# A change to a kernel

A Trainium2 kernel in raw Bass. Each change is traced through the code before it is run; then its result is given, and at the end why.

## The inputs

From the reference program:

~~~python
D_MODEL = 1024
BATCH = 1
SEQ = 256
DEPTH = 2
GRID_W = 64
CTX_LEN = 256
D_MIX = D_MODEL
HEAD_DIM = 64
CONV_CH = D_MIX // 4
CONV_K = 3
ATT_HEADS = D_MIX // 2 // HEAD_DIM
ATT_KV_HEADS = 2
ATT_GROUP = ATT_HEADS // ATT_KV_HEADS
WINDOW = 128
BLOCK = 128
GLA_HEADS = D_MIX // 4 // HEAD_DIM
GLA_DK = HEAD_DIM
GLA_DV = HEAD_DIM
GLA_RANK = 16
GLA_NORMALIZER = 16.0
GLA_CHUNK = 32
D_FF = ((8 * D_MODEL + 3 * 256 - 1) // (3 * 256)) * 256
N_MOD = 6
ROPE_BASE = 10000.0
EPS = 1e-6
COL_SIZES = (CONV_CH, CONV_CH, CONV_CH,
             ATT_HEADS * HEAD_DIM, ATT_KV_HEADS * HEAD_DIM, ATT_KV_HEADS * HEAD_DIM,
             GLA_HEADS * GLA_DK, GLA_HEADS * GLA_DK, GLA_HEADS * GLA_DV, GLA_HEADS * GLA_DV,
             2 * GLA_RANK)
N_IN = sum(COL_SIZES)
COL_SPLITS = tuple(int(v) for v in np.cumsum(COL_SIZES)[:-1])
N_MEM = 256
MLSTM_HEADS = 4
MLSTM_HEAD_DIM = D_MODEL // 16
MLSTM_WIDTH = MLSTM_HEADS * MLSTM_HEAD_DIM
MLSTM_CHUNK = 64
MLSTM_CONV = 4
def setup_inputs(seed=0):
    out = dict(first_inputs(seed))
    for name, value in second_inputs(seed + 1).items():
        if name != "x":
            out[name + "_2"] = value
    return out
def setup_inputs(seed=0):
    import zlib
    import numpy as np
    out = dict(_drawn_inputs(seed))
    spreads = {}
    factors = {'attn_sink': 3.886,
     'gla_norm_g': 3.989,
     'mlstm_b_i_2': 51.435,
     'conf_ln_b_2': 3.094,
     'norm_xattn_w_2': 3.54,
     'norm_final_w_2': 8.481,
     'mlstm_norm_w_2': 3.621}
    for name, (base, spread) in spreads.items():
        noise = np.random.default_rng([zlib.crc32(name.encode()), seed]).standard_normal(out[name].shape)
        drawn = base * np.exp(spread * noise) if base else spread * noise
        out[name] = __import__('jax').numpy.asarray(drawn.astype(out[name].dtype))
    for name, factor in factors.items():
        out[name] = (out[name] * factor).astype(out[name].dtype)
    return out
~~~

## The kernel

This version passes the check below. Parts that the changes do not touch are left out, as marked.

~~~python
from contextlib import ExitStack
import numpy as np
import concourse.bass as bass
from concourse import mybir
F32 = mybir.dt.float32
F32R = mybir.dt.float32r
U8 = mybir.dt.uint8
ALU = mybir.AluOpType
ACT = mybir.ActivationFunctionType
AX = mybir.AxisListType
P = 128
D = 1024
KT = D // P
T = 256
TT = T // P
EPS = 1e-6
DEPTH = 2
FF = 2816
FT = FF // P
# ... lines 20 to 22 left out
SLOTS = 6
SPLITS = 3
AHEAD = 2
FFN_PIECES = FT + 2 * FT // 4
MOD_PIECES = 6 * D // 256
EARLY = 8
NEG = -1.0e30
# ... lines 30 to 34 left out
    for layer in range(DEPTH):
# ... lines 36 to 38 left out
    for layer in range(DEPTH):
# ... lines 40 to 56 left out
IN_SPLITS = 11
FIRST_SPLITS = (IN_SPLITS, 2 * IN_SPLITS + 4 + 2 * FFN_PIECES)
# ... lines 59 to 65 left out
def build(nc, A, y_out):
    with ExitStack() as ctx:
# ... lines 68 to 75 left out
        xT = sb("xT", [P, KT, 2 * T])
        hT = sb("hT", [P, KT, 2 * T])
        h_lo = sb("h_lo", [P, KT, 2 * T], F32R, over="hT")
        mixT = sb("mixT", [P, KT, 2 * T])
        mix_lo = sb("mix_lo", [P, KT, 2 * T], F32R, over="mixT")
        a_hi = sb("a_hi", [P, KT, 2 * T], F32R)
        Z = sb("Z", [P, FT * 2 * T])
# ... lines 83 to 91 left out
        modT = sb("modT", [P, DEPTH, 48, 2])
        a1 = sb("a1", [P, DEPTH, 2, KT, 2])
        c_in = sb("c_in", [P, KT * 2])
        c_mat = sb("c_mat", [P, KT, 32])
        rows_a = sb("rows_a", [P, 16, 256], over="a_hi")
        sc = sb("sc", [P, 96])
# ... lines 98 to 100 left out
        bank = [psum[:, i, :] for i in range(8)]
        Zt = Z[:, :].rearrange("p (f n) -> p f n", n=2 * T)
        hflat = hT[:, :, :].rearrange("p a b -> p (a b)")
        mixflat = mixT[:, :, :].rearrange("p a b -> p (a b)")
        def const(name, lo=0, hi=None):
            a, b = CONST[name]
            return cst[:, a + lo:(b if hi is None else a + hi)]
        def v(name, layer=0, lo=0, hi=None):
            a, b = VEC[name, layer]
            return vec[:, a + lo:(b if hi is None else a + hi)]
        sems, seen = {}, {}
        def sem(name):
            if name not in sems:
                sems[name] = ctx.enter_context(nc.semaphore(name))
            return sems[name]
        def await_next(e, name, n=1):
            k = seen[e.engine, name] = seen.get((e.engine, name), 0) + n
            e.wait_ge(sem(name), k)
        def base(e, name):
            return seen.get((e.engine, name), 0)
        def advance(e, name, n):
            seen[e.engine, name] = base(e, name) + n
        def link(e, ins):
            name = f"own_{str(e.engine).split('.')[-1]}"
            ins.then_inc(sem(name), 1)
            await_next(e, name)
        def phase_end(e):
            me = {nc.tensor.engine: "pe", nc.scalar.engine: "act", nc.vector.engine: "dve"}[e.engine]
            e.drain().then_inc(sem(f"phase_{me}"), 1)
            for other in ("pe", "act", "dve"):
                if other != me:
                    await_next(e, f"phase_{other}")
        n_pieces = A["stream"].shape[0]
        stream = {"n": 0, "s": 0, "release": False}
        splits, wanted = {}, {}
        LOOP = 2 * FFN_PIECES
        def piece_slot(pe, it=0):
            n, s = stream["n"], stream["s"]
            stream["n"] += 1
            stream["s"] += 1
            pe.wait_ge(sem("piece_split"), s + 1 + it * LOOP)
            return ring_hi[:, s % SPLITS, :], ring_lo[:, n % SLOTS, :]
# ... lines 143 to 147 left out
        def split_ahead(e, who, more=1, it=0, upto=None):
            wanted[who] = wanted.get(who, AHEAD) + more
            end = wanted[who] if upto is None else min(wanted[who], upto)
            for s in range(splits.get(who, 0), end):
                n = split_place(s)
                raw, hi, lo = ring[:, n % SLOTS, :], ring_hi[:, s % SPLITS, :], ring_lo[:, n % SLOTS, :]
                if who == "act":
                    e.wait_ge(sem(f"piece_in_{n % SLOTS}"), 16 * (n // SLOTS + 1) + it * (16 * LOOP // SLOTS))
                    if s >= SPLITS:
                        e.wait_ge(sem("piece_used"), split_place(s - SPLITS) + 1 + it * LOOP)
                    e.activation(hi, raw, ACT.Copy).then_inc(sem("piece_rounded"), 1)
                else:
                    e.wait_ge(sem("piece_rounded"), s + 1 + it * LOOP)
                    e.tensor_tensor(lo, raw, hi.bitcast(F32), ALU.subtract).then_inc(sem("piece_split"), 1)
            splits[who] = end
        def mm(pe, *args, last_of=None, **kw):
            ins = pe.matmul(*args, **kw)
            if last_of:
                ins.then_inc(sem(last_of), 1)
            elif stream["release"]:
                ins.then_inc(sem("piece_used"), 1)
                stream["release"] = False
            return ins
        def whose(g, who):
# ... lines 172 to 204 stand in the diff
                    continue
                await_next(e, f"product_in_{me}")
                for ev in evs:
                    if ev[0] == "copy":
                        _, out, scale, a, b = ev
                        src = bank[g % 4][0:rows_, a:b]
# ... lines 211 to 218 left out
                    elif ev[0] == "gated":
                        _, out, gate, count = ev
                        e.wait_ge(sem("product_out_act"), count)
                        ins = e.tensor_tensor(out, bank[g % 4][:, 0:n], gate, ALU.mult)
                    else:
                        _, x, gain, a, b = ev
                        ins = e.scalar_tensor_tensor(x, bank[g % 4][0:rows_, a:b], gain, x, ALU.mult, ALU.add)
                ins.then_inc(sem(f"product_out_{me}"), 1)
                between(g)
        def h(part, k, a, b):
            return (h_lo if part else a_hi)[:, k, a:b]
        def mix(part, k, a, b):
            return (mix_lo if part else a_hi)[:, k, a:b]
        def copy(out, n, scale=1.0):
            return [("copy", out, scale, 0, n)]
        def feature_major(outs, a, b, scale=1.0, rows_=P):
            res = []
            for c, out in enumerate(outs):
                terms = [((lambda w, _, k=k, c=c: w[:, k * 256 + c * P:k * 256 + (c + 1) * P]),
# ... lines 238 to 240 left out
        def token_major(outs, first=0, lo=0, n=256, held="new"):
            res = []
            for i, out in enumerate(outs):
                t0 = (first + i) * P
                wide = 256 if lo == 0 else n
                terms = [((lambda _, p, k=k, t0=t0: h(p, k, t0, t0 + P)),
                          (lambda w, _, k=k: w[:, k * 256 + lo:k * 256 + lo + wide])) for k in range(KT)]
                res.append((terms, P, wide, copy(out, n), held if i == 0 else "same"))
            return res
        def pe_norm(pe, n0, n1):
            for k in range(KT):
# ... lines 252 to 292 stand in the diff
        def dve_split_mix(dve, kts, n):
            for k in range(kts):
                await_next(dve, "mix_rounded")
                dve.tensor_tensor(mix_lo[:, k, 0:n], mixT[:, k, 0:n], a_hi[:, k, 0:n].bitcast(F32),
                                  ALU.subtract).then_inc(sem("mix_split"), 1)
        THREE = ((0, 0), (0, 1), (1, 0))
# ... lines 299 to 320 stand in the diff
                    w = piece_slot(pe, )
                if half == 0:
                    pe.wait_ge(sem("hidden"), run * FT + f + 1)
                for d in range(4):
                    if f == 0 and half == 1:
                        pe.wait_ge(sem("down_added"), run * 8 + d + 1)
                    for i, (wp, ap) in enumerate(THREE):
                        last = f == FT - 1 and i == 2
                        mm(pe, bank[4 + d][:, 0:T], w[wp][:, (q % 4) * 512 + d * P:(q % 4) * 512 + (d + 1) * P],
# ... lines 330 to 339 stand in the diff
                    act.activation(mixT[:, f % 2, 0:T], bank[2 * (f % 2)][:, 0:T], ACT.Silu)\
                       .then_inc(sem("silu"), 1)
# ... lines 342 to 353 stand in the diff
                if f >= 1:
                    dve.wait_ge(sem("hidden_rounded"), run * FT + f)
                    dve.tensor_tensor(hid(f - 1, 1), hid(f - 1, 1, Z), hid(f - 1, 0).bitcast(F32), ALU.subtract)\
# ... lines 357 to 362 stand in the diff
                for q in range(4 * half, 4 * half + 4):
# ... lines 364 to 369 stand in the diff
            return hflat[:, (2 * (i % BUF) + e) * w:(2 * (i % BUF) + e + 1) * w]
# ... lines 371 to 377 left out
        def pe_attention(pe, pairs, between=lambda i: None):
# ... lines 379 to 428 left out
        def act_attention(act, pairs, between=lambda i: None):
# ... lines 430 to 467 left out
        def dve_attention(dve, pairs, between=lambda i: None):
# ... lines 469 to 560 left out
        def act_mod_rows(act, m, first, rows_at):
            act.wait_ge(sem("mod_sums"), m + 1)
            act.activation(rows_at[:, m - first, :], bank[6 + m % 2][:, 0:256], ACT.Copy).then_inc(sem("mod_rows"), 1)
        def pe_mod_columns(pe, first, n, rows_at):
            pe.wait_ge(sem("mod_rows"), first + n)
# ... lines 566 to 608 left out
        def dve_first(dve):
            dve.memset(c_mat[:, :, :], 0.0).then_inc(sem("c_cleared"), 1)
            dve.wait_ge(sem("vectors_in"), 16)
# ... lines 612 to 617 stand in the diff
            if i == len(IN_HEADS[0]) + 1:
# ... lines 619 to 622 left out
        def dve_mod_heads(dve, i):
            if i == len(IN_HEADS[0]) + 2:
                await_next(dve, "mod_columns")
# ... lines 626 to 636 stand in the diff
                if j >= 4:
                    await_next(pe, "rotated_read")
                mm(pe, bank[j % 4][:, 0:T], const("rot"), Zt[:, 6 + j, 0:T], start=True, stop=True,
                   last_of="rotated")
# ... lines 641 to 648 left out
        def dve_rope_conv(dve, layer):
            for j in range(5):
                await_next(dve, "rotated")
                z, t = Zt[:, 6 + j, 0:T], hT[:, j, 0:T]
                dve.tensor_tensor(t, bank[j % 4][:, 0:T], const("sin"), ALU.mult).then_inc(sem("rotated_read"), 1)
# ... lines 654 to 964 left out
        def out_groups(kts, n, gains, per_piece):
            res = []
            for d in range(KT):
                c = d % per_piece
                w_ = per_piece * P
                terms = [((lambda w, _, k=k, c=c: w[:, k * w_ + c * P:k * w_ + (c + 1) * P]),
                          (lambda _, p, k=k: mix(p, k, 0, n))) for k in range(kts)]
                evs = [("resid", xT[:, d, s * T:(s + 1) * T], gains(d, s), s * T, (s + 1) * T) for s in range(n // T)]
                res.append((terms, P, n, evs, "new" if c == 0 else "same"))
            return res
# ... lines 975 to 1006 left out
        B2_WHO = ["act", "act", "dve", "dve"] + 22 * ["act"]
        act_outs = [0, 0]
        def dve_convs(dve, layer):
            spread = len(B2_WHO) - 4
            def step(g):
# ... lines 1012 to 1017 left out
                if g == 3:
                    dve.wait_ge(sem("product_out_dve"), base(dve, "product_in_dve"))
# ... lines 1020 to 1031 left out
                if g >= 10:
# ... lines 1033 to 1039 left out
                    else:
                        ins = dve.scalar_tensor_tensor(z2(c), UP[:, c, j:j + T], w, z2(c), ALU.mult, ALU.add)
                    if j == 3:
                        ins.then_inc(sem("m_conv"), 1)
                    else:
# ... lines 1045 to 1050 stand in the diff
            await_next(pe, "log_f")
            mm(pe, bank[0][:, 0:4], const("tri"), SG[:, 0, 4:8], start=True, stop=True, last_of=None)
            mm(pe, bank[1][:, 0:4], const("ones"), SG[:, 0, 4:8], start=True, stop=False, last_of=None)
            mm(pe, bank[1][:, 0:4], const("tri"), SG[:, 1, 4:8], start=False, stop=True, last_of="f_sums")
            for c in range(2):
                await_next(pe, "ln_squared")
                mm(pe, bank[3][:, 0:T], const("mean"), z2(8 + c), start=c == 0, stop=c == 1,
                   last_of="ln_var" if c == 1 else None)
            phase_end(pe)
        def act_b2_gates_ln(act, layer):
            act_log_sigmoid(act, sc[:, 0:24].rearrange("p (t c) -> p t c", t=2))
            for c in range(2):
# ... lines 1063 to 1070 stand in the diff
            for c in range(2):
                await_next(act, "ln_scaled")
                act.activation(mixT[:, 2 + c, 0:T], z2(6 + c), ACT.Silu, bias=v("ln_b", layer, c, c + 1))
            phase_end(act)
        def dve_b2_gates_ln(dve, layer):
            bias = v("gate_b", layer).unsqueeze(1).to_broadcast([P, 2, 16])
# ... lines 1077 to 1086 left out
            dve.tensor_tensor(z, z, t, ALU.subtract).then_inc(sem("log_f"), 1)
# ... lines 1088 to 1162 left out
        def x_groups(layer):
            g = []
            for j in range(2):
                g += feature_major([z2(2 * j), z2(2 * j + 1)], 0, T, float(P) ** -0.5)
            for j in range(2):
                g += feature_major([z2(4 + 2 * j), z2(5 + 2 * j)], T, 2 * T)
            for j in range(2):
                g += token_major([tok[:, t * 768 + 256 * j:t * 768 + 256 * (j + 1)] for t in range(2)], 2)
            return g
# ... lines 1172 to 1442 left out
        def dve_experts(dve, pre, first):
            n0, w0 = splits["dve"], wanted["dve"]
# ... lines 1445 to 1455 left out
            splits["dve"], wanted["dve"] = n0, w0
        def release_now(pe):
# ... lines 1458 to 1465 stand in the diff
        block = ctx.enter_context(nc.Block())
        @block.sync
        def _(sp):
# ... lines 1469 to 1473 left out
            for n in range(2 * SLOTS):
                if n == 2:
                    sp.dma_start(xT[:, :, 0:T], A["xT"]).then_inc(sem("x_in"), 16)
                    sp.dma_start(xT[:, :, T:2 * T], A["ctxT"]).then_inc(sem("x_in"), 16)
# ... lines 1478 to 1494 left out
            sp.wait_ge(sem("phase_dve"), EXPERT_PHASES)
# ... lines 1496 to 1503 left out
            sp.dma_start(y_out, hT[:, :, 0:T]).then_inc(sem("y_stored"), 16)
            sp.wait_ge(sem("y_stored"), 16)
        @block.tensor
        def _(pe):
            for layer in range(DEPTH):
# ... lines 1509 to 1517 stand in the diff
                phase_end(pe)
                pe_gla_gates(pe, layer)
                pe_gla_levels(pe, layer)
# ... lines 1521 to 1537 stand in the diff
                pe_attention(pe, mlstm_pairs())
                phase_end(pe)
                pe_m_norm(pe, layer)
# ... lines 1541 to 1558 stand in the diff
                    pe_router(pe)
# ... lines 1560 to 1567 left out
        def _(act):
            for layer in range(DEPTH):
# ... lines 1570 to 1577 stand in the diff
                phase_end(act)
                act_gla_gates(act, layer)
                act_gla_levels(act, layer)
# ... lines 1581 to 1600 stand in the diff
                phase_end(act)
                act_m_norm(act, layer)
# ... lines 1603 to 1622 stand in the diff
                    act_router(act)
                    act_experts(act, "e", 0)
                    phase_end(act)
                    with act.If(act.value_load(overflow[0:1, 0:1], min_val=0, max_val=1) > 0):
# ... lines 1627 to 1645 stand in the diff
                phase_end(dve)
                dve_gla_gates(dve, layer)
                dve_gla_levels(dve, layer)
# ... lines 1649 to 1670 stand in the diff
                phase_end(dve)
                dve_m_norm(dve, layer)
# ... lines 1673 to 1692 stand in the diff
# ... lines 1693 to 1695 left out
                    with dve.If(dve.value_load(overflow[0:1, 0:1], min_val=0, max_val=1) > 0):
                        link(dve, dve.tensor_scalar(POS[:, :, :], POS[:, :, :], -float(P), None, ALU.add))
                        dve.memset(place_w[1], 0.0)
# ... lines 1699 to 1715 stand in the diff
    c["ident"] = np.eye(P)
    c["mean"] = np.full((P, P), 1.0 / D)
# ... lines 1718 to 1732 left out
    after = np.where(r[None, :] >= r[:, None], 0.0, NEG)
    upto = np.where(r[None, :] <= r[:, None], 0.0, NEG)
# ... lines 1735 to 1785 left out
        for _ in range(2 if l == 0 else 1):
# ... lines 1787 to 1833 left out
        stream=np.concatenate(pieces, 0), xT=turned(i["x"][0]), ctxT=turned(i["ctx"][0]), memT=turned(i["mem_2"][0]),
# ... lines 1835 to 1844 left out
~~~

## The check

Each version is built for the chip and then run in the instruction-level simulator with its race detector on. The run must end, and the outputs must be finite and agree with the reference within bounds. A version can fail by a data race, a semaphore race, a deadlock, NaN or inf, wrong values, a read of memory that it has not written, or a refusal by the build. The simulator fills memory that was never written with NaN and refuses most reads of bytes that still belong to an earlier tile.

## Change 1, to the kernel above

~~~diff
--- before.py
+++ after.py
@@ -172,33 +172,42 @@
             if isinstance(who, list):
                 return who[g]
             return who or ("act" if g % 2 == 0 else "dve")
-        def pe_products(pe, groups, ready, who=None, between=lambda g: None):
+        def pe_products(pe, groups, ready, who=None, late=None):
             counts = {"act": base(pe, "product_out_act"), "dve": base(pe, "product_out_dve")}
-            ends = []
-            for g, (terms, rows_, n, _, held) in enumerate(groups):
-                if g >= 4:
-                    w, k = ends[g - 4]
-                    pe.wait_ge(sem(f"product_out_{w}"), k)
-                if held == "new":
-                    hi, lo = piece_slot(pe)
-                for k, (stationary, moving) in enumerate(terms):
-                    if g == 0:
-                        await_next(pe, ready)
-                    for i, (w, a) in enumerate(((hi, 0), (hi, 1), (lo, 0))):
-                        last = k == len(terms) - 1 and i == 2
-                        mm(pe, bank[g % 4][:, 0:n], stationary(w, a), moving(w, a), start=k == 0 and i == 0, stop=last,
-                           last_of=f"product_in_{whose(g, who)}" if last else None)
-                if g + 1 == len(groups) or groups[g + 1][4] == "new":
+            ends, weights = [], []
+            front = min(4, len(groups))
+            def term(g, k):
+                terms, rows_, n, _, _ = groups[g]
+                stationary, moving = terms[k]
+                hi, lo = weights[g]
+                for i, (w, a) in enumerate(((hi, 0), (hi, 1), (lo, 0))):
+                    last = k == len(terms) - 1 and i == 2
+                    mm(pe, bank[g % 4][:, 0:n], stationary(w, a), moving(w, a), start=k == 0 and i == 0, stop=last,
+                       last_of=f"product_in_{whose(g, who)}" if last else None)
+                if k == len(terms) - 1 and (g + 1 == len(groups) or groups[g + 1][4] == "new"):
                     stream["release"] = True
+            for g, group in enumerate(groups):
                 w = whose(g, who)
                 counts[w] += 1
                 ends.append((w, counts[w]))
-                between(g)
+                if g >= 4:
+                    pe.wait_ge(sem(f"product_out_{ends[g - 4][0]}"), ends[g - 4][1])
+                weights.append(piece_slot(pe) if group[4] == "new" else weights[-1])
+                if g < front - 1:
+                    continue
+                for k in range(len(group[0])):
+                    if g == front - 1:
+                        await_next(pe, ready)
+                        for first in range(g):
+                            term(first, k)
+                    if late and g == late:
+                        await_next(pe, "late_split")
+                    term(g, k)
             for w, k in counts.items():
                 seen[pe.engine, f"product_out_{w}"] = k
-        def take_products(e, me, groups, who=None, between=lambda g: None, upto=None):
+        def take_products(e, me, groups, who=None, between=lambda g: None, upto=None, begun=False):
             for g, (_, rows_, n, evs, held) in enumerate(groups):
-                if held == "new":
+                if held == "new" and (g or not begun):
                     split_ahead(e, me, upto=upto)
                 if whose(g, who) != me:
                     between(g)
@@ -252,41 +261,87 @@
                 await_next(pe, "squared")
                 mm(pe, bank[0][:, n0:n1], const("mean"), hT[:, k, n0:n1], start=k == 0, stop=k == KT - 1,
                    last_of="mean_square" if k == KT - 1 else None)
+        def pe_mean(pe, b, tiles, n0, n1, last_of="mean_square"):
+            sq = base(pe, "squared")
+            for k in tiles:
+                if k == tiles[0]:
+                    await_next(pe, "squares_summed")
+                else:
+                    pe.wait_ge(sem("squared"), sq + k + 1)
+                mm(pe, bank[b][:, n0:n1], const("mean"), hT[:, k, n0:n1], start=k == tiles[0], stop=k == tiles[-1],
+                   last_of=last_of if k == tiles[-1] else None)
+            advance(pe, "squared", KT)
+        def act_square(act, k, n0, n1, gains=None):
+            ins = act.activation(hT[:, k, n0:n1], xT[:, k, n0:n1], ACT.Square)
+            if gains:
+                ins = act.activation(hT[:, k, T:2 * T], xT[:, k, n0:n1], ACT.Square, scale=gains(k))
+            ins.then_inc(sem("squared"), 1)
         def act_squares(act, n0, n1):
             for k in range(KT):
-                act.activation(hT[:, k, n0:n1], xT[:, k, n0:n1], ACT.Square).then_inc(sem("squared"), 1)
-        def act_norm(act, n0, n1, segments, split=True, squares=True):
-            if squares:
-                act_squares(act, n0, n1)
+                act_square(act, k, n0, n1)
+        def dve_sum_squares(dve, k, n0, n1, last):
+            dve.wait_ge(sem("squared"), base(dve, "squared") + k + 1)
+            ins = dve.tensor_tensor(hT[:, k, n0:n1], hT[:, k - 1, n0:n1], hT[:, k, n0:n1], ALU.add)
+            if last:
+                ins.then_inc(sem("squares_summed"), 1)
+            else:
+                link(dve, ins)
+        def act_square_residual(n):
+            def step(act, g):
+                if g == 0:
+                    act.preload_act_table_set("natural_log")
+                act.wait_ge(sem("product_out_dve"), base(act, "product_out_dve") + g + 1)
+                act_square(act, g, 0, n)
+                if g == KT - 1:
+                    advance(act, "product_out_dve", KT)
+            return step
+        def dve_sum_residual(n):
+            def step(dve, g):
+                if 0 < g < KT - 1:
+                    dve_sum_squares(dve, g, 0, n, g == KT - 2)
+                if g == KT - 1:
+                    advance(dve, "squared", KT)
+            return step
+        def act_rms(act, b, n0, n1):
             await_next(act, "mean_square")
             rs = mixT[:, 0, n0:n1]
-            link(act, act.activation(rs, bank[0][:, n0:n1], ACT.Ln, bias=EPS))
+            link(act, act.activation(rs, bank[b][:, n0:n1], ACT.Ln, bias=EPS))
             act.activation(rs, rs, ACT.Exp, scale=-0.5).then_inc(sem("inverse_rms"), 1)
-            for k in range(KT if split else 0):
+        def act_apply(act, segments):
+            for k in range(KT):
                 await_next(act, "normed")
-                for a, b, gain, shift in segments:
-                    if shift is not None:
-                        ins = act.activation(hT[:, k, a:b], hT[:, k, a:b], ACT.Identity, bias=shift(k))
-                if segments[0][3] is not None:
-                    link(act, ins)
-                act.activation(a_hi[:, k, n0:n1], hT[:, k, n0:n1], ACT.Copy).then_inc(sem("h_rounded"), 1)
-        def dve_norm(dve, n0, n1, segments, split=True):
+                for a, b, gain, shift, rs in segments:
+                    hi, z = a_hi[:, k, a:b], hT[:, k, a:b]
+                    if shift is None:
+                        ins = act.activation(hi, z, ACT.Copy)
+                    else:
+                        ins = act.activation(hi, z, ACT.Identity, bias=shift(k))
+                ins.then_inc(sem("h_rounded"), 1)
+        def dve_apply(dve, segments, ready="h_split"):
             def rest(k):
                 await_next(dve, "h_rounded")
-                dve.tensor_tensor(h_lo[:, k, n0:n1], hT[:, k, n0:n1], a_hi[:, k, n0:n1].bitcast(F32),
-                                  ALU.subtract).then_inc(sem("h_split"), 1)
+                for a, b, gain, shift, rs in segments:
+                    hi, lo, z = a_hi[:, k, a:b].bitcast(F32), h_lo[:, k, a:b], hT[:, k, a:b]
+                    if shift is None:
+                        ins = dve.tensor_tensor(lo, z, hi, ALU.subtract)
+                    else:
+                        ins = dve.scalar_tensor_tensor(lo, z, shift(k), hi, ALU.add, ALU.subtract)
+                ins.then_inc(sem(ready), 1)
+            for k in range(KT):
+                for a, b, gain, shift, rs in segments:
+                    ins = dve.scalar_tensor_tensor(hT[:, k, a:b], xT[:, k, a:b], gain(k), rs, ALU.mult, ALU.mult)
+                ins.then_inc(sem("normed"), 1)
+                if k:
+                    rest(k - 1)
+            rest(KT - 1)
+        def act_last_norm(act):
+            act_squares(act, 0, T)
+            act_rms(act, 0, 0, T)
+        def dve_last_norm(dve):
             await_next(dve, "inverse_rms")
             for k in range(KT):
-                for a, b, gain, shift in segments:
-                    ins = dve.scalar_tensor_tensor(hT[:, k, a:b], xT[:, k, a:b], gain(k), mixT[:, 0, a:b],
-                                                   ALU.mult, ALU.mult)
-                if split:
-                    ins.then_inc(sem("normed"), 1)
-                    if k >= 2:
-                        rest(k - 2)
-            if split:
-                rest(KT - 2)
-                rest(KT - 1)
+                dve.scalar_tensor_tensor(hT[:, k, 0:T], xT[:, k, 0:T], v("final2", 0, k, k + 1), mixT[:, 0, 0:T],
+                                         ALU.mult, ALU.mult)
         def act_split_mix(act, kts, n):
             for k in range(kts):
                 act.activation(a_hi[:, k, 0:n], mixT[:, k, 0:n], ACT.Copy).then_inc(sem("mix_rounded"), 1)
@@ -299,22 +354,27 @@
         def hid(f, part, of=None):
             at = f * 2 * T + part * T
             return (Zr if of is None else of)[:, at:at + T]
-        def pe_ffn(pe, run, off=0, first=False):
-            for f in range(FT):
-                w = piece_slot(pe, )
-                if f >= 2:
-                    pe.wait_ge(sem("hidden_full"), run * FT + f - 1)
+        def pe_ffn(pe, run, off=0, ready="h_split"):
+            def up(w, f, half, k):
+                for i, (wp, ap) in enumerate(THREE):
+                    last = k == KT - 1 and i == 2
+                    mm(pe, bank[2 * (f % 2) + half][:, 0:T], w[wp][:, k * 256 + half * P:k * 256 + (half + 1) * P],
+                       h(ap, k, off, off + T), start=k == 0 and i == 0, stop=last,
+                       last_of="up" if last and half else None)
+                if k == KT - 1 and half:
+                    stream["release"] = True
+            w = [piece_slot(pe), piece_slot(pe)]
+            for k in range(KT):
+                await_next(pe, ready)
+                for f in range(2):
+                    for half in range(2):
+                        up(w[f], f, half, k)
+            for f in range(2, FT):
+                w = piece_slot(pe)
+                pe.wait_ge(sem("hidden_full"), run * FT + f - 1)
                 for half in range(2):
                     for k in range(KT):
-                        if first and f == 0 and half == 0:
-                            await_next(pe, "h_split")
-                        for i, (wp, ap) in enumerate(THREE):
-                            last = k == KT - 1 and i == 2
-                            mm(pe, bank[2 * (f % 2) + half][:, 0:T],
-                               w[wp][:, k * 256 + half * P:k * 256 + (half + 1) * P],
-                               h(ap, k, off, off + T), start=k == 0 and i == 0, stop=last,
-                               last_of="up" if last and half else None)
-                stream["release"] = True
+                        up(w, f, half, k)
             for q in range(2 * FT):
                 half, f = divmod(q, FT)
                 if q % 4 == 0:
@@ -330,10 +390,12 @@
                            hid(f, ap), start=f == 0 and i == 0, stop=last, last_of="down" if last else None)
                 if q % 4 == 3:
                     stream["release"] = True
-        def act_ffn(act, run):
+        def act_ffn(act, run, off, begun=True, gains=None):
+            act.preload_act_table_set("silu_and_others")
             for f in range(FT + 1):
                 if f < FT:
-                    split_ahead(act, "act")
+                    if f or not begun:
+                        split_ahead(act, "act")
                     act.wait_ge(sem("up"), run * FT + f + 1)
                     if f >= 2:
                         act.wait_ge(sem("hidden_full"), run * FT + f - 1)
@@ -342,12 +404,20 @@
                 if f >= 1:
                     act.wait_ge(sem("hidden_full"), run * FT + f)
                     act.activation(hid(f - 1, 0), hid(f - 1, 1, Z), ACT.Copy).then_inc(sem("hidden_rounded"), 1)
+            act.preload_act_table_set("natural_log")
             for j in range(FT // 2):
                 split_ahead(act, "act")
-        def dve_ffn(dve, run, off, gains):
+                if j in (FT // 4 + 1, FT // 2 - 1):
+                    half = int(j > FT // 4 + 1)
+                    for q in range(4 * half, 4 * half + 4):
+                        act.wait_ge(sem("down_added"), run * 8 + q + 1)
+                        act_square(act, q, off, off + T, gains)
+        def dve_ffn(dve, run, off, gains, begun=True, upto=4, n1=None):
+            n1 = off + T if n1 is None else n1
             for f in range(FT + 1):
                 if f < FT:
-                    split_ahead(dve, "dve")
+                    if f or not begun:
+                        split_ahead(dve, "dve")
                     dve.wait_ge(sem("silu"), run * FT + f + 1)
                     dve.tensor_tensor(hid(f, 1, Z), mixT[:, f % 2, 0:T], bank[2 * (f % 2) + 1][:, 0:T], ALU.mult)\
                        .then_inc(sem("hidden_full"), 1)
@@ -357,6 +427,9 @@
                        .then_inc(sem("hidden"), 1)
             for j in range(FT // 2):
                 split_ahead(dve, "dve")
+                if j == FT // 4 + 1:
+                    for k in range(1, 4):
+                        dve_sum_squares(dve, k, off, n1, k + 1 == upto)
                 if j not in (FT // 4, FT // 2 - 1):
                     continue
                 half = int(j > FT // 4)
@@ -364,6 +437,9 @@
                     dve.wait_ge(sem("down"), run * 8 + q + 1)
                     ps, x = bank[4 + q % 4][:, 0:T], xT[:, q, off:off + T]
                     dve.scalar_tensor_tensor(x, ps, gains(q), x, ALU.mult, ALU.add).then_inc(sem("down_added"), 1)
+            for k in range(4, upto):
+                dve_sum_squares(dve, k, off, n1, k + 1 == upto)
+            advance(dve, "squared", KT)
         BUF, TURN, MIX = 3, 2, 3
         def s_buf(pair, i, e):
             w = 514 if pair["sinks"] else 258
@@ -612,6 +688,7 @@
             await_next(dve, "mod_columns")
             dve_mod_take(dve, 0, EARLY)
             dve.wait_ge(sem("x_in"), 32)
+            advance(dve, "squared", KT)
         def pe_mod_heads(pe, i):
             if i < len(IN_HEADS[0]):
                 pe_mod_piece(pe, IN_HEADS[0][i])
@@ -626,11 +703,9 @@
                 dve_mod_take(dve, EARLY, IN_HEADS[0].stop - EARLY)
         def batch(layer):
             return (IN_LEVELS[0].start if layer == 0 else IN_ROPE[1].start), IN_LEVELS[layer].stop
-        def b1_segments(layer, which, n):
-            segs = [(s * T, (s + 1) * T,
-                     (lambda k, s=s: a1[:, layer, which, k, s:s + 1]),
-                     (lambda k, s=s: modT[:, layer, 24 * which + k, s:s + 1])) for s in range(n // T)]
-            return segs
+        def b1_segment(layer, which, s):
+            return (s * T, (s + 1) * T, (lambda k: a1[:, layer, which, k, s:s + 1]),
+                    (lambda k: modT[:, layer, 24 * which + k, s:s + 1]), mixT[:, 0, s * T:(s + 1) * T])
         U = Zt[:, 19:22, :].rearrange("p a b -> p (a b)")[:, 0:2 * 2 * 258].rearrange("p (c s n) -> p c s n", c=2, s=2)
         def pe_rope(pe, layer):
             for j in range(5):
@@ -1045,6 +1120,8 @@
                         link(dve, ins)
             return step
         def pe_b2_gates_ln(pe, layer):
+            if layer == 0:
+                mm(pe, bank[4][:, 0:T], const("mean"), hT[:, KT - 1, T:2 * T], start=True, stop=True, last_of="mem_mean")
             for c in range(2):
                 mm(pe, bank[2][:, 0:T], const("mean"), z2(6 + c), start=c == 0, stop=c == 1,
                    last_of="ln_mean" if c == 1 else None)
@@ -1063,8 +1140,13 @@
                 await_next(act, "ln_centred")
                 act.activation(z2(8 + c), z2(6 + c), ACT.Square).then_inc(sem("ln_squared"), 1)
             await_next(act, "ln_var")
+            if layer == 0:
+                await_next(act, "mem_mean")
+                act.activation(rs_mem, bank[4][:, 0:T], ACT.Ln, bias=EPS)
             link(act, act.activation(hT[:, 4, 0:T], bank[3][:, 0:T], ACT.Ln, bias=EPS, scale=4.0))
             act.activation(hT[:, 4, 0:T], hT[:, 4, 0:T], ACT.Exp, scale=-0.5).then_inc(sem("ln_rms"), 1)
+            if layer == 0:
+                act.activation(rs_mem, rs_mem, ACT.Exp, scale=-0.5)
             for c in range(4):
                 await_next(act, "m_conv")
                 act.activation(z2(c), z2(c), ACT.Silu)
@@ -1458,8 +1540,43 @@
             if stream["release"]:
                 pe.drain().then_inc(sem("piece_used"), 1)
                 stream["release"] = False
-        b2_seg = lambda name, layer: [(0, T, (lambda k: v(name, layer, k, k + 1)), None)]
-        mem_seg = lambda layer: b2_seg("norm_x", layer) + [(T, 2 * T, (lambda k: v("norm_mem", layer, k, k + 1)), None)]
+        rs_mem = c_mat[:, :, :].rearrange("p k s -> p (k s)")
+        rs_two = Zt[:, 21, :]
+        both_gains = sc[:, 84:92]
+        def b2_segment(name, layer):
+            return (0, T, (lambda k: v(name, layer, k, k + 1)), None, mixT[:, 0, 0:T])
+        def mem_segment(layer):
+            return (T, 2 * T, (lambda k: v("norm_mem", layer, k, k + 1)), None, rs_mem)
+        two_segment = (0, T, (lambda k: both_gains[:, k:k + 1]), None, rs_two[:, T:2 * T])
+        def act_two_norms(act):
+            await_next(act, "two_means")
+            link(act, act.activation(rs_two[:, 0:T], bank[0][:, 0:T], ACT.Ln, bias=EPS))
+            await_next(act, "mean_of_normed")
+            link(act, act.activation(rs_two[:, T:2 * T], rs_two[:, T:2 * T], ACT.Ln, bias=EPS * EPS))
+            act.activation(rs_two, rs_two, ACT.Exp, scale=-0.5).then_inc(sem("inverse_rms"), 1)
+        def dve_two_norms(dve):
+            dve.tensor_tensor(both_gains, v("final1"), v("norm_mix", 0), ALU.mult)
+            await_next(dve, "two_means")
+            dve.tensor_scalar(rs_two[:, T:2 * T], bank[0][:, 0:T], EPS, None, ALU.mult)
+            dve.drain()
+            dve.tensor_tensor(rs_two[:, T:2 * T], rs_two[:, T:2 * T], bank[0][:, T:2 * T], ALU.add)\
+               .then_inc(sem("mean_of_normed"), 1)
+        def dve_first_normed(dve):
+            for k in range(KT):
+                dve.scalar_tensor_tensor(xT[:, k, 0:T], xT[:, k, 0:T], v("final1", 0, k, k + 1), rs_two[:, 0:T],
+                                         ALU.mult, ALU.mult)
+        def act_mem_squares(act, g):
+            if g == 8:
+                act.wait_ge(sem("mem_in"), 16)
+            if 8 <= g < 8 + KT:
+                k = g - 8
+                act.activation(hT[:, k, T:2 * T], xT[:, k, T:2 * T], ACT.Square).then_inc(sem("mem_squared"), 1)
+        def dve_mem_sums(dve, g):
+            if 8 <= g < 8 + KT:
+                k = g - 8
+                await_next(dve, "mem_squared")
+                if k:
+                    link(dve, dve.tensor_tensor(hT[:, k, T:2 * T], hT[:, k - 1, T:2 * T], hT[:, k, T:2 * T], ALU.add))
         one = lambda q, s: 1.0
         def gate_gain(layer, which):
             return lambda d, s: modT[:, layer, 16 + 24 * which + d, s:s + 1]
@@ -1509,9 +1626,7 @@
                 n = 2 * T if layer == 0 else T
                 if layer == 0:
                     pe_first(pe)
-                else:
-                    pe_norm(pe, 0, 2 * T)
-                pe_products(pe, b1_groups(layer), "h_split")
+                pe_products(pe, b1_groups(layer), "h_split", late=10 if layer else None)
                 phase_end(pe)
                 pe_rope(pe, layer)
                 pe_attention(pe, b1_pairs(layer), (lambda i: pe_mod_heads(pe, i)) if layer == 0 else lambda i: None)
@@ -1521,17 +1636,15 @@
                 pe_gla_out(pe, layer)
                 pe_gla_norm(pe, layer)
                 pe_products(pe, out_groups(KT, n, gate_gain(layer, 0), 2), "mix_split", "dve")
-                phase_end(pe)
-                pe_norm(pe, 0, n)
-                pe_ffn(pe, 2 * layer, first=True)
+                pe_mean(pe, 4, (6, 7), 0, n)
+                pe_ffn(pe, 2 * layer)
                 if layer == 0:
-                    pe_ffn(pe, 1, T)
-                phase_end(pe)
-            pe_norm(pe, 0, T)
-            phase_end(pe)
-            phase_end(pe)
+                    pe_ffn(pe, 1, T, "late_split")
+                    pe_mean(pe, 0, (7,), 0, T, None)
+                    pe_mean(pe, 0, (3, 4, 5, 6, 7), T, 2 * T)
+                else:
+                    pe_mean(pe, 0, (3, 4, 5, 6, 7), 0, 2 * T, "two_means")
             for layer in range(DEPTH):
-                pe_norm(pe, 0, T)
                 pe_products(pe, b2_groups(layer), "h_split", B2_WHO)
                 phase_end(pe)
                 pe_b2_gates_ln(pe, layer)
@@ -1541,18 +1654,16 @@
                 pe_attention(pe, fox_pairs())
                 phase_end(pe)
                 pe_products(pe, out_groups(KT, T, one, 2), "mix_split", "dve")
-                phase_end(pe)
-                pe_norm(pe, 0, 2 * T)
-                pe_products(pe, x_groups(layer), "h_split")
+                pe_mean(pe, 4, (6, 7), 0, T)
+                pe_products(pe, x_groups(layer), "h_split", late=4)
                 phase_end(pe)
                 pe_attention(pe, x_pairs())
                 phase_end(pe)
                 pe_products(pe, out_groups(4, T, one, 4), "mix_split", "dve")
-                phase_end(pe)
-                pe_norm(pe, 0, T)
+                pe_mean(pe, 4, (6, 7), 0, T)
                 if layer == 0:
-                    pe_ffn(pe, 3, first=True)
-                    phase_end(pe)
+                    pe_ffn(pe, 3)
+                    pe_mean(pe, 0, (3, 4, 5, 6, 7), 0, T)
                 else:
                     pe_products(pe, router_groups(), "h_split")
                     phase_end(pe)
@@ -1570,8 +1681,14 @@
                 n = 2 * T if layer == 0 else T
                 if layer == 0:
                     act_first(act)
-                act_norm(act, 0, 2 * T, b1_segments(layer, 0, 2 * T), squares=layer > 0)
-                take_products(act, "act", b1_groups(layer), upto=FIRST_SPLITS[layer])
+                act_rms(act, 0, 0, 2 * T)
+                if layer == 0:
+                    act_apply(act, [b1_segment(0, 0, 0), b1_segment(0, 0, 1)])
+                else:
+                    act_apply(act, [b1_segment(1, 0, 0)])
+                    split_ahead(act, "act", upto=FIRST_SPLITS[layer])
+                    act_apply(act, [b1_segment(1, 0, 1)])
+                take_products(act, "act", b1_groups(layer), upto=FIRST_SPLITS[layer], begun=layer == 1)
                 phase_end(act)
                 act_rope(act, layer)
                 act_attention(act, b1_pairs(layer), (lambda i: act_mod_heads(act, i)) if layer == 0 else lambda i: None)
@@ -1581,20 +1698,27 @@
                 act_gla_out(act, layer)
                 act_gla_norm(act, layer)
                 act_split_mix(act, KT, n)
-                take_products(act, "act", out_groups(KT, n, gate_gain(layer, 0), 2), "dve")
-                phase_end(act)
-                act_norm(act, 0, n, b1_segments(layer, 1, n))
-                act_ffn(act, 2 * layer)
+                square = act_square_residual(n)
+                take_products(act, "act", out_groups(KT, n, gate_gain(layer, 0), 2), "dve", lambda g: square(act, g))
+                act_rms(act, 4, 0, n)
+                act_apply(act, [b1_segment(layer, 1, 0)])
+                split_ahead(act, "act")
                 if layer == 0:
-                    act_ffn(act, 1)
-                phase_end(act)
-            act_norm(act, 0, T, [(0, T, None, None)], split=False)
-            phase_end(act)
-            phase_end(act)
+                    act_apply(act, [b1_segment(layer, 1, 1)])
+                    act_ffn(act, 0, 0)
+                    act_ffn(act, 1, T, begun=False)
+                else:
+                    act_ffn(act, 2, 0, gains=lambda k: v("final1", 0, k, k + 1))
             for layer in range(DEPTH):
-                act_norm(act, 0, T, b2_seg("norm_mix", layer))
+                if layer == 0:
+                    act_two_norms(act)
+                    act_apply(act, [two_segment])
+                else:
+                    act_rms(act, 0, 0, T)
+                    act_apply(act, [b2_segment("norm_mix", 1)])
                 act_outs[layer] = base(act, "product_in_act")
-                take_products(act, "act", b2_groups(layer), B2_WHO)
+                take_products(act, "act", b2_groups(layer), B2_WHO,
+                              (lambda g: act_mem_squares(act, g)) if layer == 0 else lambda g: None)
                 phase_end(act)
                 act_b2_gates_ln(act, layer)
                 act_attention(act, mlstm_pairs())
@@ -1603,20 +1727,23 @@
                 act_attention(act, fox_pairs())
                 phase_end(act)
                 act_split_mix(act, KT, T)
-                take_products(act, "act", out_groups(KT, T, one, 2), "dve")
-                phase_end(act)
-                act_norm(act, 0, 2 * T, mem_seg(layer))
-                take_products(act, "act", x_groups(layer))
+                square = act_square_residual(T)
+                take_products(act, "act", out_groups(KT, T, one, 2), "dve", lambda g: square(act, g))
+                act_rms(act, 4, 0, T)
+                act_apply(act, [b2_segment("norm_x", layer)])
+                split_ahead(act, "act")
+                act_apply(act, [mem_segment(layer)])
+                take_products(act, "act", x_groups(layer), begun=True)
                 phase_end(act)
                 act_attention(act, x_pairs())
                 phase_end(act)
                 act_split_mix(act, 4, T)
-                take_products(act, "act", out_groups(4, T, one, 4), "dve")
-                phase_end(act)
-                act_norm(act, 0, T, b2_seg("norm_ffn", layer))
+                square = act_square_residual(T)
+                take_products(act, "act", out_groups(4, T, one, 4), "dve", lambda g: square(act, g))
+                act_rms(act, 4, 0, T)
+                act_apply(act, [b2_segment("norm_ffn", layer)])
                 if layer == 0:
-                    act_ffn(act, 3)
-                    phase_end(act)
+                    act_ffn(act, 3, 0, begun=False)
                 else:
                     take_products(act, "act", router_groups())
                     phase_end(act)
@@ -1627,19 +1754,25 @@
                         act_experts(act, "o", N_EXP // 2)
                     act.nop()
                     phase_end(act)
-            act_norm(act, 0, T, [(0, T, None, None)], split=False)
+            act_last_norm(act)
         @block.vector
         def _(dve):
             for layer in range(DEPTH):
                 n = 2 * T if layer == 0 else T
                 if layer == 0:
                     dve_first(dve)
-                dve_norm(dve, 0, 2 * T, b1_segments(layer, 0, 2 * T))
+                await_next(dve, "inverse_rms")
+                if layer == 0:
+                    dve_apply(dve, [b1_segment(0, 0, 0), b1_segment(0, 0, 1)])
+                else:
+                    dve_apply(dve, [b1_segment(1, 0, 0)])
+                    split_ahead(dve, "dve", upto=FIRST_SPLITS[layer])
+                    dve_apply(dve, [b1_segment(1, 0, 1)], "late_split")
                 if layer == 0:
                     dve.wait_ge(sem("rest_in"), 48)
                     link(dve, dve.tensor_copy(lvl_mask[:, :, :].rearrange("p l n -> p (l n)"), Z[:, 0:LEVELS * P]))
                 dve.memset(lr_ones, 1.0).then_inc(sem("masks_taken"), 1)
-                take_products(dve, "dve", b1_groups(layer), upto=FIRST_SPLITS[layer])
+                take_products(dve, "dve", b1_groups(layer), upto=FIRST_SPLITS[layer], begun=layer == 1)
                 phase_end(dve)
                 dve_rope_conv(dve, layer)
                 dve_attention(dve, b1_pairs(layer), (lambda i: dve_mod_heads(dve, i)) if layer == 0 else lambda i: None)
@@ -1649,22 +1782,32 @@
                 dve_gla_out(dve, layer)
                 dve_gla_norm(dve, layer)
                 dve_split_mix(dve, KT, n)
-                take_products(dve, "dve", out_groups(KT, n, gate_gain(layer, 0), 2), "dve")
-                phase_end(dve)
-                dve_norm(dve, 0, n, b1_segments(layer, 1, n))
-                dve_ffn(dve, 2 * layer, 0, lambda q: gate_gain(layer, 1)(q, 0))
+                total = dve_sum_residual(n)
+                take_products(dve, "dve", out_groups(KT, n, gate_gain(layer, 0), 2), "dve", lambda g: total(dve, g))
+                await_next(dve, "inverse_rms")
+                dve_apply(dve, [b1_segment(layer, 1, 0)])
+                split_ahead(dve, "dve")
                 if layer == 0:
-                    dve_ffn(dve, 1, T, lambda q: gate_gain(layer, 1)(q, 1))
-                phase_end(dve)
-            dve_norm(dve, 0, T, [(0, T, (lambda k: v("final1", 0, k, k + 1)), None)], split=False)
-            phase_end(dve)
-            dve.wait_ge(sem("mem_in"), 16)
-            for k in range(KT):
-                dve.tensor_copy(xT[:, k, 0:T], hT[:, k, 0:T])
-            phase_end(dve)
+                    dve_apply(dve, [b1_segment(layer, 1, 1)], "late_split")
+                    dve_ffn(dve, 0, 0, lambda q: gate_gain(0, 1)(q, 0), upto=KT)
+                    dve_ffn(dve, 1, T, lambda q: gate_gain(0, 1)(q, 1), begun=False)
+                else:
+                    dve_ffn(dve, 2, 0, lambda q: gate_gain(1, 1)(q, 0), n1=2 * T)
             for layer in range(DEPTH):
-                dve_norm(dve, 0, T, b2_seg("norm_mix", layer))
-                take_products(dve, "dve", b2_groups(layer), B2_WHO, dve_convs(dve, layer))
+                if layer == 0:
+                    dve_two_norms(dve)
+                    await_next(dve, "inverse_rms")
+                    dve_apply(dve, [two_segment])
+                    dve_first_normed(dve)
+                else:
+                    await_next(dve, "inverse_rms")
+                    dve_apply(dve, [b2_segment("norm_mix", 1)])
+                convs = dve_convs(dve, layer)
+                def step(g):
+                    convs(g)
+                    if layer == 0:
+                        dve_mem_sums(dve, g)
+                take_products(dve, "dve", b2_groups(layer), B2_WHO, step)
                 phase_end(dve)
                 dve_b2_gates_ln(dve, layer)
                 dve_attention(dve, mlstm_pairs())
@@ -1673,20 +1816,23 @@
                 dve_attention(dve, fox_pairs())
                 phase_end(dve)
                 dve_split_mix(dve, KT, T)
-                take_products(dve, "dve", out_groups(KT, T, one, 2), "dve")
-                phase_end(dve)
-                dve_norm(dve, 0, 2 * T, mem_seg(layer))
-                take_products(dve, "dve", x_groups(layer))
+                total = dve_sum_residual(T)
+                take_products(dve, "dve", out_groups(KT, T, one, 2), "dve", lambda g: total(dve, g))
+                await_next(dve, "inverse_rms")
+                dve_apply(dve, [b2_segment("norm_x", layer)])
+                split_ahead(dve, "dve")
+                dve_apply(dve, [mem_segment(layer)], "late_split")
+                take_products(dve, "dve", x_groups(layer), begun=True)
                 phase_end(dve)
                 dve_attention(dve, x_pairs())
                 phase_end(dve)
                 dve_split_mix(dve, 4, T)
-                take_products(dve, "dve", out_groups(4, T, one, 4), "dve")
-                phase_end(dve)
-                dve_norm(dve, 0, T, b2_seg("norm_ffn", layer))
+                total = dve_sum_residual(T)
+                take_products(dve, "dve", out_groups(4, T, one, 4), "dve", lambda g: total(dve, g))
+                await_next(dve, "inverse_rms")
+                dve_apply(dve, [b2_segment("norm_ffn", layer)])
                 if layer == 0:
-                    dve_ffn(dve, 3, 0, lambda q: 1.0)
-                    phase_end(dve)
+                    dve_ffn(dve, 3, 0, lambda q: 1.0, begun=False)
                 else:
                     take_products(dve, "dve", router_groups())
                     phase_end(dve)
@@ -1699,17 +1845,15 @@
                         dve_experts(dve, "o", N_EXP // 2)
                     dve.nop()
                     phase_end(dve)
-            dve_norm(dve, 0, T, [(0, T, (lambda k: v("final2", 0, k, k + 1)), None)], split=False)
+            dve_last_norm(dve)
             dve.drain().then_inc(sem("y_ready"), 1)
         @block.gpsimd
         def _(pool):
             for layer in range(DEPTH):
                 pool_sinks(pool, b1_pairs(layer), layer * B1_PHASES // DEPTH + 2)
-            for other in ("pe", "act", "dve"):
-                pool.wait_ge(sem(f"phase_{other}"), B1_PHASES)
             pool.dma_start(xT[:, :, T:2 * T], A["memT"]).then_inc(sem("mem_in"), 16)
-EXPERT_PHASES = 41
-B1_PHASES = 18
+EXPERT_PHASES = 30
+B1_PHASES = 14
 def constants():
     r = np.arange(P)
     c = {}
~~~

### Trace

1. The hunks, in order.
- `pe_products`/`take_products`: the first four groups interleave by `k` over banks 0-3. `late` waits on `late_split`, and `begun` skips one split.
- Norm helpers: `pe_mean` (bank 4 or 0), `act_square`, `dve_sum_squares`, `act_square_residual` (waits on `product_out_dve`), `dve_sum_residual`, `act_rms`, `act_apply`, `dve_apply` (hT, h_lo, a_hi, mixT).
- `pe_ffn`, `act_ffn`, `dve_ffn`: two weight pieces taken at the start, squares and sums appended.
- `dve_first`: advances `squared` by 8. `b1_segment` now carries `rs`.
- `pe_b2_gates_ln`, `act_b2_gates_ln`: the mean for mem in bank 4, `rs_mem` in c_mat.
- New helpers: `rs_two` in `Zt[:, 21]`, `both_gains` in `sc[:, 84:92]`, the two-norm functions, squares and sums for mem.
- Engine bodies: many `phase_end` calls removed. Pool loses its `B1_PHASES` waits. `EXPERT_PHASES` 41 to 30, `B1_PHASES` 18 to 14.

2. Phase counts. Each b1 layer drops two `phase_end` calls (4 in all) and the final1 section drops two. Each b2 layer drops two (4), and the layer 0 FFN drops one. The total is 11, and 41 - 11 = 30. B1 goes from 9 to 7 per layer, so 14 fits. The counts close.

3. Interleaved products and weights. For `x_groups`, groups 0 and 1 share piece A, and 2 and 3 share piece B. `AHEAD = 2` leaves both split before the phase. At k = 7, `term(1, 7)` sets `release`, and the first matmul of `term(2, 7)` has no `last_of`, so it raises `piece_used`. `out_groups(..., 2)` has the same pairs, and with `per_piece` 4 one piece serves the front. Four separate pieces in a front would exceed `SPLITS = 3`. `b1_groups` and `b2_groups` are left out, so no finding rests there. `late=4` for `x_groups` fits: groups 0-3 read 0:T, group 4 is the first on T:2T.

4. FFN start. After the last out piece, act has split FFN pieces 0 and 1. The extra `split_ahead` for piece 2 waits for the last out piece, whose release rides on the first matmul of `pe_mean(pe, 4, (6, 7), ...)`. That precedes `mean_square`, which act has already awaited. Run 1 writes up banks 0-3 only after run 0's `hidden` waits, which follow `hidden_full`. No cycle.

5. The squares during the residual, first use, b1 layer 0. `square` does

`act.wait_ge(sem("product_out_dve"), base(act, "product_out_dve") + g + 1)`

and then reads `xT[:, g, 0:n]`. The xT writer is DVE: `scalar_tensor_tensor(x, bank..., gain, x, ...)` followed by `ins.then_inc(sem(f"product_out_{me}"), 1)`. Does `base(act, ...)` equal the count already on the semaphore at that point?

6. `base(e, name)` is `seen.get((e.engine, name), 0)`, keyed per engine. `pe_products` sets `seen[pe.engine, "product_out_dve"]`, under PE's key. In `take_products`, act advances only `product_in_act`, through `await_next(e, f"product_in_{me}")`; a group of the other engine goes to `between(g)` and `continue`. The function ends at `between(g)` with no advance. The only printed advance of act's key is `advance(act, "product_out_dve", KT)` in the new step itself, at g = 7. So the printed base is 0 for the first call.

7. What is on the semaphore then? `b1_groups(0)` runs with `who=None`, so odd groups belong to DVE, and each raises `product_out_dve`. Layer 1 uses `late=10`, so that list has more than ten groups, at least five for DVE there. For layer 0, N_IN is 256·3 + 512 + 128·2 + 256·4 + 32 = 2592 columns, over `IN_SPLITS = 11` pieces. Even at one group per piece, DVE has five. These increments come before the phase end, hence before any residual product.

8. So at g = 0 act waits for `product_out_dve` >= 1 with at least 5 already there, and the wait passes at once. Act squares `xT[:, 0]` while DVE's residual update of that tile may not have been issued. What else could order the two? Act's `split_ahead` before g = 0 waits only for `piece_in` and `piece_used` of earlier weights. `act_split_mix` feeds DVE and PE, and nothing returns to act. PE cannot finish group 0 before all eight `mix_split` counts arrive, since the front is interleaved over k. Act's read therefore stands unordered against DVE's read-modify-write of `xT[:, 0, 0:2T]`. At g = 1 to 4 the targets 2 to 5 are met the same way.

9. Could left-out act code have advanced this key? `advance` and `base` exist in the base kernel, so a hidden use is possible. The printed convention suggests otherwise: `dve_convs` counts outputs by `base(dve, "product_in_dve")`, and `act_outs` is taken from `product_in_act`. Both sidestep `product_out` bookkeeping on the consumers. On the printed lines nothing brings act's base to the semaphore's value.

10. The sums do not catch it. `dve_sum_squares(dve, g, ...)` waits for `squared`, which act raises early; DVE itself is in order. The mean would also be of old xT values, so wrong numbers would follow if the race were not reported.

11. The two norms. PE's last mean in bank 0 before them raises `two_means`. Act then runs `act.activation(rs_two[:, 0:T], bank[0][:, 0:T], ACT.Ln, ...)`. DVE, after the same wait, runs `dve.tensor_scalar(rs_two[:, T:2 * T], bank[0][:, 0:T], EPS, ...)`. Nothing orders these two reads of one bank across all quadrants. The Trainium skill's page "PSUM — Partial Sum Buffer" counts a ScalarE read against a VectorE read on one bank and quadrant as a `PSUM_COLLISION`. This is a second fault of the same class, met later; whether the simulator reports read against read is less certain.

12. Pool's mem load. Its destination is `xT[:, :, T:2 * T]`. The last b1 reader of that half is layer 1's late `dve_apply`, before layer 1's first phase end, the eighth. `pool_sinks` receives 7 + 2 = 9; its body is left out, so that order is not proved from print. From layer 1 on, `n = T`, so residuals leave the half alone. Act waits on `mem_in` at g = 8, and DVE's sums follow `mem_squared`, which orders DVE's later reads.

13. Other new memory. `rs_mem` is 8·32 = 256 columns of c_mat, which matches T. `rs_two` overlays `hid(21, ...)`; its writers wait on `two_means`, issued after the last down matmul. `hT` T:2T is written by the gained squares before the sums read it. h_lo over hT: `dve_apply` reads and writes the same tile by the same engine after `h_rounded`. For runs 0 and 1, run 0's squares touch only hT 0:T, while run 1's matmuls read T:2T. These close. In `pe_mean(pe, 0, (7,), 0, T, None)` a later start on T:2T clears only bits, and the first half is complete, so its data stay.

14. Weighing. The earliest fault is the stale base for `product_out_dve` on act, in b1 layer 0's output projection: act's reads of xT are unordered with DVE's writes. The bank 0 reads in the two norms come later. Wrong values are the consequence behind the first. The remaining doubt is a hidden advance of act's key. The forecast is a data race on xT.

Verdict before the run: it fails with a data race (chance of passing: 22 in 100).

### Result

The version failed with a data race.

~~~text
RaceCondition: Single-core race (core 0)
WRITE(xT_49) without proper synchronization with prior op READ(xT_49) which is Activation instruction #248, but this WRITE is only synchronized with Activation instructions through #247.
Prior Instruction I-19837 : ACT Activation wait:S[product_out_dve]>=1 out=[dt.float32@hT_50_set:[[4096, 128], [1, 512]]] in=[dt.float32@xT_49_set:[[4096, 128], [1, 512]], 0, 1, 0] func=ActivationFunctionType.Square  update:S[squared]++1
Current Instruction I-24772 : DVE TensorScalarPtr wait:S[product_in_dve]>=14 out=[dt.float32@xT_49_set:[[4096, 128], [1, 256]]] in=[dt.float32@psum_set:[[4096, 128], [1, 256]], dt.float32@modT_65_set+32:[[192, 128], [1, 1]], dt.float32@xT_49_set:[[4096, 128], [1, 256]]] op0=AluOpType.mult reverse0=False op1=AluOpType.add reverse1=False apply_transpose=False is_tensor_scalar_addr=False is_scalar_tensor_tensor=True is_tensor_tensor_scan=False negate_second_output=False 
~~~

## Trying a fix

Steps 5 to 8 found this fault. Activation #248 waits for `product_out_dve` >= 1 before squaring `xT`, but the DVE write's own wait, `product_in_dve` >= 14, makes it the 14th group. The repair can count DVE's earlier groups under act's key, serving all residual steps.

~~~diff
--- before.py
+++ after.py
@@ -211,4 +211,6 @@
                     split_ahead(e, me, upto=upto)
                 if whose(g, who) != me:
+                    if me == "act":
+                        advance(e, "product_out_dve", 1)
                     between(g)
                     continue
@@ -291,8 +293,6 @@
                 if g == 0:
                     act.preload_act_table_set("natural_log")
-                act.wait_ge(sem("product_out_dve"), base(act, "product_out_dve") + g + 1)
+                act.wait_ge(sem("product_out_dve"), base(act, "product_out_dve"))
                 act_square(act, g, 0, n)
-                if g == KT - 1:
-                    advance(act, "product_out_dve", KT)
             return step
         def dve_sum_residual(n):
~~~

Act now counts each DVE group before `between(g)`, so the first square waits for 14 and later ones stay exact, with no second advance by `KT`. DVE raises the count before its own `between(g)`, so no cycle appears. A left-out use of act's key could double count. The unordered bank 0 reads of the two norms and left-out uses of `Z`, `hT` and `sc` may hide a second fault. Chance of passing: 62 in 100.

The patched version failed with a data race.

~~~text
PsumBankConflict: PSUM bank conflict (core 0): Activation READ(psum) and the earlier DVE READ(psum) both use PSUM bank 0, partitions 0-31, and nothing orders them: the earlier instruction is DVE instruction #1021 and engine Activation is only synchronized with DVE instructions through #1019. Two engines may not access one 2048-byte PSUM bank within the same 32-partition quadrant at the same time, reads included and whether or not their bytes overlap (here partitions 0-127 on DVE and 0-127 on Activation): the bank is one single-ported RAM per partition and the hardware does not arbitrate. On trn2 the NEFF runs to completion and NRT reports TRAINIUM_NC_ERROR_TYPE_PSUM_COLLISION (NRT_EXEC_COMPLETED_WITH_ERR, code 1004), a colliding read can return corrupted data and a colliding Activation or DVE write is mostly dropped; measured for every pairing of a PE write, an Activation read or write and a DVE read or write in one block, clean across quadrants and across banks. Order the two with a semaphore wait, or put them on different banks. (neuron-cc's scheduler fences such pairs, in a pass c
~~~

### A second try, on top of the first

The first fault is gone: the run gets past the `xT` race to one that it hid, which step 11 foresaw. Activation's read of bank 0 is synchronized with DVE only through #1019, while DVE #1021 also reads bank 0. In `act_two_norms`, act waits for `two_means` and reads `bank[0][:, 0:T]`; in `dve_two_norms`, the same wait releases DVE's `tensor_scalar` on that bank, likely #1021. PE's increment orders neither reader after the other. DVE's second bank read, behind a drain, raises `mean_of_normed`, but act awaits that only after its own read. The repair can put act's read after both DVE reads. Moving the existing wait up does so without a new semaphore. Other printed means are read from PSUM by act alone. The rest of the message is cut.

~~~diff
--- before.py
+++ after.py
@@ -1551,6 +1551,6 @@
         def act_two_norms(act):
             await_next(act, "two_means")
+            await_next(act, "mean_of_normed")
             link(act, act.activation(rs_two[:, 0:T], bank[0][:, 0:T], ACT.Ln, bias=EPS))
-            await_next(act, "mean_of_normed")
             link(act, act.activation(rs_two[:, T:2 * T], rs_two[:, T:2 * T], ACT.Ln, bias=EPS * EPS))
             act.activation(rs_two, rs_two, ACT.Exp, scale=-0.5).then_inc(sem("inverse_rms"), 1)
~~~

`mean_of_normed` rises when DVE's last bank 0 read completes, so act's read follows both. DVE waits for nothing from act before raising it, so no cycle arises, and every count stays. PE rewrites bank 0 only after `h_split`, which follows `inverse_rms`. The left-out layouts of `z2`, `UP` and `sc`, the overlay `rs_two`, and Pool's ordering of the mem load could still hide a fault. Chance of passing: 62 in 100.

The patched version passed the check.

The run confirms both orders, act's `xT` squares after DVE's updates and act's bank 0 read after DVE's reads; it was not run on a chip. The patch cures both faults. It gives up the overlap of act's `Ln` with DVE's two bank reads, and the kept `two_means` wait is now redundant. "Other printed means are read from PSUM by act alone" goes too far: the reader of `ln_mean` is left out.

## Why change 1 failed

The target of a wait on a running count must include the earlier increments. Here the target starts from the waiting engine's own record of them: `base` reads `seen`, which is kept per engine. Before the change act waited on no residual count. The `phase_end` between the residual products and the squares, which act and DVE both called, ordered them instead.

The second rule is that two engines' accesses to one PSUM bank and quadrant need an order, reads included. Before the change `dve_norm` did not read the mean from PSUM: it used act's result in `mixT`.

A chip would be harmed: by the Trainium skill's architecture page the engines are independent and unsynchronised access is a real hazard. The squares could use old `xT`, and the colliding bank reads could return wrong data.

The trace in hindsight. The forecast of a data race on `xT` was right. Steps 5 to 8 decided it. Step 7's "at least five" was a lower bound; the message gives 13 earlier DVE products, so all eight targets are stale, not only the targets 1 to 5 that step 8 covers. Step 9 left open a hidden advance; the printed `>=1` settles that act's base was 0. Step 11 named the second fault and doubted whether the simulator reports a read against a read. The run after the first try reported it. The messages do not show how the left-out `pool_sinks` body of step 12 orders the mem load, but the patched version ran with it unchanged and passed.

To carry over. When a change makes an engine wait on a running semaphore count that it never waited on before, check that the target includes all earlier increments. Where the target starts from the waiting engine's own base, it is that base that must have been advanced past them, not just the issuer's or another waiter's. When it lets two engines read one PSUM bank in the same 32-partition quadrant after the same signal, order those reads too, or put them on different banks.
